# A change to a kernel

A Trainium2 kernel in Tile. Each change is traced through the code before it is run; then its result is given, and at the end why.

## The inputs

From the reference program:

~~~python
D_MODEL = 1024
BATCH = 1
SEQ = 1024
DEPTH = 2
A_HEADS = 4
A_KEY_DIM = 128
A_VAL_DIM = 128
A_KEY_WIDTH = A_HEADS * A_KEY_DIM
A_WIDTH = A_HEADS * A_VAL_DIM
HGRN_CHUNK = 64
B_WIDTH = D_MODEL - A_WIDTH
B_BLOCKS = 8
B_BLOCK_DIM = B_WIDTH // B_BLOCKS
B_CONV = 4
RG_C = 8.0
C_HEADS = 16
C_HEAD_DIM = D_MODEL // C_HEADS
Q_BLOCK = 128
D_FF = 2816
FFN_CONV = 3
EPS = 1e-6
N_EVEN = (DEPTH + 1) // 2
N_ODD = DEPTH // 2
EVEN_SIZES = (A_KEY_WIDTH, A_KEY_WIDTH, A_WIDTH, A_WIDTH, B_WIDTH, B_WIDTH)
EVEN_IN = sum(EVEN_SIZES)
ODD_SIZES = (D_MODEL, D_MODEL, D_MODEL, C_HEADS)
ODD_IN = sum(ODD_SIZES)
kernel_name = 'hybrid_hgrn2_rglru_fox_convffn'
_drawn_inputs = setup_inputs
def setup_inputs(seed: int = 0) -> dict:
    key = jax.random.key(seed)
    ks = jax.random.split(key, 20)
    f32 = jnp.float32
    nrm = jax.random.normal
    a0 = jax.random.uniform(ks[11], (N_EVEN, B_WIDTH), f32, 0.9 ** (1.0 / RG_C), 0.999 ** (1.0 / RG_C))
    return {
        'x': nrm(ks[0], (BATCH, SEQ, D_MODEL), f32),
        'norm_gains': 1.0 + 0.1 * nrm(ks[1], (DEPTH, 4, D_MODEL), f32),
        'even_w_in': nrm(ks[2], (N_EVEN, D_MODEL, EVEN_IN), f32) * D_MODEL ** -0.5,
        'hgrn_lb_logits': 0.1 * nrm(ks[3], (DEPTH + 1, A_KEY_WIDTH), f32),
        'hgrn_norm': 1.0 + 0.1 * nrm(ks[4], (N_EVEN, A_WIDTH), f32),
        'rg_conv_w': nrm(ks[5], (N_EVEN, B_CONV, B_WIDTH), f32) * B_CONV ** -0.5,
        'rg_conv_b': 0.01 * nrm(ks[6], (N_EVEN, B_WIDTH), f32),
        'rg_wa': nrm(ks[7], (N_EVEN, B_BLOCKS, B_BLOCK_DIM, B_BLOCK_DIM), f32) * B_BLOCK_DIM ** -0.5,
        'rg_ba': 0.01 * nrm(ks[8], (N_EVEN, B_WIDTH), f32),
        'rg_wx': nrm(ks[9], (N_EVEN, B_BLOCKS, B_BLOCK_DIM, B_BLOCK_DIM), f32) * B_BLOCK_DIM ** -0.5,
        'rg_bx': 0.01 * nrm(ks[10], (N_EVEN, B_WIDTH), f32),
        'rg_lambda': jnp.log(a0) - jnp.log1p(-a0),
        'even_w_out': nrm(ks[12], (N_EVEN, A_WIDTH + B_WIDTH, D_MODEL), f32) * (A_WIDTH + B_WIDTH) ** -0.5,
        'odd_w_in': nrm(ks[13], (N_ODD, D_MODEL, ODD_IN), f32) * D_MODEL ** -0.5,
        'fox_f_bias': jax.random.uniform(ks[14], (N_ODD, C_HEADS), f32, 1.0, 5.0),
        'odd_w_out': nrm(ks[15], (N_ODD, D_MODEL, D_MODEL), f32) * D_MODEL ** -0.5,
        'ffn_w_up': nrm(ks[16], (DEPTH, D_MODEL, 2 * D_FF), f32) * D_MODEL ** -0.5,
        'ffn_conv_w': nrm(ks[17], (DEPTH, FFN_CONV, 2 * D_FF), f32) * FFN_CONV ** -0.5,
        'ffn_conv_b': 0.01 * nrm(ks[18], (DEPTH, 2 * D_FF), f32),
        'ffn_w_down': nrm(ks[19], (DEPTH, D_FF, D_MODEL), f32) * D_FF ** -0.5,
    }
def setup_inputs(seed=0):
    import zlib
    import numpy as np
    out = dict(_drawn_inputs(seed))
    spreads = {}
    factors = {'hgrn_lb_logits': 8.0, 'rg_ba': 34.946, 'rg_bx': 25.755, 'ffn_conv_b': 4.76}
    for name, (base, spread) in spreads.items():
        noise = np.random.default_rng([zlib.crc32(name.encode()), seed]).standard_normal(out[name].shape)
        drawn = base * np.exp(spread * noise) if base else spread * noise
        out[name] = __import__('jax').numpy.asarray(drawn.astype(out[name].dtype))
    for name, factor in factors.items():
        out[name] = (out[name] * factor).astype(out[name].dtype)
    return out
~~~

## The kernel

This version passes the check below. Parts that the changes do not touch are left out, as marked.

~~~python
from contextlib import ExitStack
import concourse.bass as bass
import concourse.tile as tile
from concourse import mybir
from concourse.masks import make_identity
from concourse._compat import with_exitstack
F32 = mybir.dt.float32
F32R = mybir.dt.float32r
I32 = mybir.dt.int32
BF16 = mybir.dt.bfloat16
U8 = mybir.dt.uint8
AF = mybir.ActivationFunctionType
ALU = mybir.AluOpType
AX = mybir.AxisListType
PSUM = bass.MemoryType.PSUM
DRAM = bass.MemoryType.DRAM
P = 128
D = 1024
T = 1024
KT = D // P
HT = 512
NH = T // HT
DFF = 2816
FT = DFF // P
EPS = 1e-6
NEG = -3.0e38
NSLOT = 23
NHALF = 11
KEY_STEPS, SCORE_STEPS, GATE_STEPS, MIX_STEPS, OUT_STEPS = 26, 8, 14, 20, 20
NORM_STEPS, DOWN_NORM_STEPS, TURN_STEPS = (36, 46), (32, 42), 2
ROOT, SPREAD = (5, 4), (7, 7)
PASSES = ((0, 1), (2, 3)), ((0, 1), (2,), (3,))
@with_exitstack
def hybrid_kernel(
    ctx: ExitStack,
    tc: tile.TileContext,
    x: bass.AP,
    x_cols: bass.AP,
    gains: bass.AP,
    gain_cols: bass.AP,
    vecs: bass.AP,
    conv: bass.AP,
    fox_bias: bass.AP,
    w_first: bass.AP,
    w_mix: bass.AP,
    w_gates: bass.AP,
    w_out0: bass.AP,
    w_qkv: bass.AP,
    w_forget: bass.AP,
    w_out1: bass.AP,
    w_up: bass.AP,
    w_down: bass.AP,
    out: bass.AP,
):
    nc = tc.nc
    act, dve, pe, pool = nc.scalar, nc.vector, nc.tensor, nc.gpsimd
    const = ctx.enter_context(tc.tile_pool(name="const", bufs=1))
    dram = ctx.enter_context(tc.tile_pool(name="dram", bufs=1, space=DRAM))
    hpool = ctx.enter_context(tc.tile_pool(name="hpool", bufs=4))
    spool = ctx.enter_context(tc.tile_pool(name="spool", bufs=NSLOT))
    mpool = ctx.enter_context(tc.tile_pool(name="mpool", bufs=NHALF))
    rawp = ctx.enter_context(tc.tile_pool(name="rawp", bufs=3))
    wp = ctx.enter_context(tc.tile_pool(name="wp", bufs=4))
    small = ctx.enter_context(tc.tile_pool(name="small", bufs=3))
    psp = ctx.enter_context(tc.tile_pool(name="psp", bufs=2, space=PSUM))
    low = [False]
    def slot(name, shape=(P, D), dt=F32):
        return spool.tile(list(shape), dt, tag="s4", name=name)
    def half_slot(name, shape=(P, HT), dt=F32):
        return mpool.tile(list(shape), dt, tag="s2", name=name)
    def bank(name):
        return psp.tile([P, HT], F32, tag="b4", name=name, bufs=4)
    def pj():
        return psp.tile([P, HT], F32, tag="pj", name="pj")
    def tr():
        return psp.tile([P, 4, P], F32, tag="tr", name="tr")
    x_rows = [x[0, t * P : (t + 1) * P, :] for t in range(8)]
    out_rows = [out[0, t * P : (t + 1) * P, :] for t in range(8)]
    mids = [
        [dram.tile([P, D], F32, tag=f"mid{i}_{t}", name=f"mid{i}_{t}") for t in range(8)]
        for i in range(3)
    ]
    ident = const.tile([P, P], F32, name="ident")
    make_identity(nc, ident)
    later = []
    def after(n, fn):
        later.append([n, fn])
    def run_later(force=False):
        for it in later:
            it[0] -= 1
        while later:
            due = [it for it in later if force or it[0] <= 0]
            if not due:
                break
            for it in due:
                later.remove(it)
                it[1]()
    def rsqrt(v, n, tagp):
        y = small.tile([P, n], F32, tag=f"ry{n}", name=f"ry_{tagp}")
        c = small.tile([P, n], F32, tag=f"rc{n}", name=f"rc_{tagp}")
        dve.tensor_scalar(
            out=y.bitcast(I32), in0=v.bitcast(I32), scalar1=-0.5, scalar2=float(0x5F3759DF),
            op0=ALU.mult, op1=ALU.add,
        )
        for _ in range(3):
            dve.tensor_tensor(out=c, in0=y, in1=y, op=ALU.mult)
            dve.scalar_tensor_tensor(out=c, in0=c, scalar=-0.5, in1=v, op0=ALU.mult, op1=ALU.mult)
            dve.scalar_tensor_tensor(out=y, in0=c, scalar=1.5, in1=y, op0=ALU.add, op1=ALU.mult)
        return y
    def log1p_into(o, e, tmp, tmp2):
        dve.tensor_scalar(out=tmp, in0=e, scalar1=2.0, scalar2=None, op0=ALU.add)
        dve.reciprocal(out=tmp, in_=tmp)
        dve.tensor_tensor(out=tmp, in0=tmp, in1=e, op=ALU.mult)
        dve.tensor_tensor(out=tmp2, in0=tmp, in1=tmp, op=ALU.mult)
        dve.tensor_scalar(out=o, in0=tmp2, scalar1=1.0 / 15.0, scalar2=None, op0=ALU.mult)
        for n in (13, 11, 9, 7, 5, 3):
            dve.scalar_tensor_tensor(out=o, in0=o, scalar=1.0 / n, in1=tmp2, op0=ALU.add, op1=ALU.mult)
        dve.scalar_tensor_tensor(out=o, in0=o, scalar=1.0, in1=tmp, op0=ALU.add, op1=ALU.mult)
    def load_split(src, a, alloc=None):
        b = HT // a
        raw = rawp.tile([P, a, b], F32, tag="raw", name="raw")
        nc.sync.dma_start(out=raw, in_=src)
        if alloc is None:
            hl = wp.tile([P, 2, a, b], F32R, tag="hl", name="hl")
        else:
            hl = alloc([P, 2, a, b])
        act.copy(hl[:, 0], raw)
        (pool if low[0] else dve).tensor_tensor(out=hl[:, 1], in0=raw, in1=hl[:, 0].bitcast(F32), op=ALU.subtract)
        return hl
    def split(hi, lo, src):
        act.copy(hi, src)
        dve.tensor_tensor(out=lo, in0=src, in1=hi.bitcast(F32), op=ALU.subtract)
    def mm3(o, wh, wl, xh, xl, start, stop):
        pe.matmul(o, wh, xh, start=start, stop=False)
        pe.matmul(o, wh, xl, start=False, stop=False)
        pe.matmul(o, wl, xh, start=False, stop=stop)
    def load_cols(w, alloc=None):
        return [load_split(w[i].rearrange("p (k c) -> p k c", k=4), 4, alloc) for i in range(2)]
    def proj_steps(o, wt, h, half):
        hh, hl = h[half]
        for k in range(KT):
            w = wt[k // 4]
            mm3(o, w[:, 0, k % 4], w[:, 1, k % 4], hh[:, k, :], hl[:, k, :], k == 0, k == KT - 1)
            yield
    def proj_cols(o, wt, h, half):
        for _ in proj_steps(o, wt, h, half):
            run_later()
    def new_half(i):
        return tuple(hpool.tile([P, KT, HT], F32R, tag="hT", name=f"h{s}{i}") for s in "hl")
    def new_h():
        return [new_half(i) for i in range(NH)]
    def gain_bcast(l, i):
        gs = []
        for n in range(2):
            g = half_slot(f"gain{l}{i}")
            nc.gpsimd.dma_start(out=g, in_=gains[l, i, n * HT : (n + 1) * HT].partition_broadcast(P))
            gs.append(g)
        return gs
    def root(a, b):
        nv, y, c = (small.tile([P, 1], F32, tag=f"r{t}", name=f"r{t}") for t in "vyc")
        dve.tensor_scalar(out=a, in0=a, scalar1=D * EPS, scalar2=None, op0=ALU.add)
        dve.tensor_scalar(out=nv, in0=b, scalar1=a, scalar2=-0.5 / D, op0=ALU.add, op1=ALU.mult)
        dve.tensor_scalar(
            out=y.bitcast(I32), in0=nv.bitcast(I32), scalar1=-0.5, scalar2=float(0x5F3759DF - 2**30 - 2**22),
            op0=ALU.mult, op1=ALU.add,
        )
        for _ in range(3):
            dve.tensor_scalar(out=c, in0=y, scalar1=y, scalar2=nv, op0=ALU.mult, op1=ALU.mult)
            dve.scalar_tensor_tensor(out=y, in0=c, scalar=1.5, in1=y, op0=ALU.add, op1=ALU.mult)
        return y
    def moments(n, parts):
        if n == 1:
            return root(*parts)
        ss = small.tile([P, n], F32, tag=f"m{n}", name="ss")
        srcs = parts if isinstance(parts, list) else [parts]
        if len(srcs) == 2:
            dve.tensor_tensor(out=ss, in0=srcs[0], in1=srcs[1], op=ALU.add)
            dve.tensor_scalar(out=ss, in0=ss, scalar1=1.0 / D, scalar2=EPS, op0=ALU.mult, op1=ALU.add)
        else:
            dve.tensor_scalar(out=ss, in0=srcs[0], scalar1=1.0 / D, scalar2=EPS, op0=ALU.mult, op1=ALU.add)
        return rsqrt(ss, n, "m")
    def norm_rows(xts, g, spare=None):
        n = len(xts)
        ss = small.tile([P, n], F32, tag=f"ss{n}", name="ss")
        hts = []
        for i in range(n):
            ht = spare[i] if spare else slot("ht")
            act.activation(out=ht, in_=xts[i], func=AF.Square, accum_out=ss[:, i : i + 1])
            hts.append(ht)
# ... lines 190 to 197 left out
        return hts
    def turns(ts, hts, h):
        def turn(t, ht, q):
            hh, hl = h[t // 4]
            c0 = (t % 4) * P
            tp = tr()
            for k in range(4):
                pe.transpose(tp[:, k, :], ht[:, (4 * q + k) * P : (4 * q + k + 1) * P], ident)
            split(hh[:, 4 * q : 4 * q + 4, c0 : c0 + P], hl[:, 4 * q : 4 * q + 4, c0 : c0 + P], tp)
        return [lambda t=t, ht=ht, q=q: turn(t, ht, q) for t, ht in zip(ts, hts) for q in range(2)]
    def turn_later(ts, hts, h, n):
        for i, fn in enumerate(turns(ts, hts, h)):
            after(n + TURN_STEPS * i, fn)
    def pre_norm(ts, xts, g, h):
        hts = norm_rows(xts, g)
        turn_later(ts, hts, h, NORM_STEPS[ts[0] // 2 % 2])
    def tok_proj(half, tiles, wsrc, xsrc, gpost, dst, tail, early, passes=((0, 1, 2, 3),), beside=None, part=None, kept={}, primed=None):
        nk = len(tiles)
        ss0 = small.tile([P, 4], F32, tag="ss0", name="ss0")
        ss1 = small.tile([P, 4], F32, tag="ss1", name="ss1")
        def product(nh, acc, ks):
            for k in ks:
                w = kept[k] if nh and k in kept else load_split(wsrc(k, nh), 1)
                if beside and nh == 0:
                    beside(k)
                at = tiles[k]
                for tt, o in acc.items():
                    ah = at[:, 0, tt * P : (tt + 1) * P]
                    al = at[:, 1, tt * P : (tt + 1) * P]
                    mm3(o, ah, al, w[:, 0, 0], w[:, 1, 0], k == ks[0], k == ks[-1])
                    run_later()
        acc = {tt: bank("dn") for tt in range(4)}
        product(0, acc, range(nk))
# ... lines 231 to 235 left out
        def squares(tts):
            for tt in tts:
                y1[tt] = slot("y1")
                if part:
                    dve.tensor_tensor(out=y1[tt][:, :HT], in0=acc[tt], in1=part[tt], op=ALU.add)
                    acc[tt] = y1[tt][:, :HT]
                junk = half_slot("junk") if len(tts) == 1 else y1[tt][:, HT:]
                act.activation(out=junk, in_=acc[tt], func=AF.Square, accum_out=ss1[:, tt : tt + 1])
        def gains(tts):
            for tt in tts:
                dve.tensor_tensor(out=y1[tt][:, HT:], in0=acc[tt], in1=gpost[1], op=ALU.mult)
        def load_res(tt):
            xt = slot("xt")
            nc.sync.dma_start(out=xt, in_=xsrc[4 * half + tt])
            return xt
        res, rest = {}, []
        for ps in passes:
            if part:
                acc = dict(enumerate([pj(), pj()] + [tr().rearrange("p a b -> p (a b)") for _ in range(2)]))
                product(1, acc, [nk - 1])
            else:
                acc = {tt: bank("dn") for tt in ps}
                product(1, acc, sorted(range(nk), key=lambda k: (k + 0.5 if k < len(kept) else (k - len(kept) + 0.7) * nk / (nk - len(kept)))))
            if early:
                squares(ps)
                if primed and ps == passes[-1]:
                    primed()
                if primed:
                    res = {tt: load_res(tt) for tt in ps}
                gains(ps)
            for n in range(0, len(ps), 2):
                tts = ps[n : n + 2]
                xts, spare = [], []
                last = len(tts) == 1
                if not early:
                    squares(tts)
                if last:
                    gains(tts)
                cols = slice(tts[0], tts[-1] + 1)
                rs = moments(len(tts), [ss0[:, cols], ss1[:, cols]])
                if not early and not last:
                    gains(tts)
                for i, tt in enumerate(tts):
                    xt = res.pop(tt) if tt in res else load_res(tt)
                    y, r = y1[tt], rs[:, i : i + 1]
                    for cs, src in ((slice(0, HT), y0[tt]), (slice(HT, D), y[:, HT:])):
                        dve.scalar_tensor_tensor(
                            out=y[:, cs], in0=src, scalar=r, in1=xt[:, cs], op0=ALU.mult, op1=ALU.add
                        )
                    if len(tts) == 1:
                        nc.scalar.dma_start(out=dst[4 * half + tt][:, :HT], in_=y[:, :HT])
                        nc.sync.dma_start(out=dst[4 * half + tt][:, HT:], in_=y[:, HT:])
                    else:
                        nc.sync.dma_start(out=dst[4 * half + tt], in_=y)
                    xts.append(y)
# ... lines 291 to 295 left out
    def tail_to(hn, g):
        return lambda ts, xts, _: pre_norm(ts, xts, g, hn)
    def ffn(l, h, xsrc, dst, tail, primed=None):
        gpost = gain_bcast(l, 3)
        cw = cws[l]
        for half in range(NH):
# ... lines 302 to 335 left out
            if half == 0:
                tok_proj(half, acts, wsrc, xsrc, gpost, dst, tail, True)
                continue
            nroom = 4 if l else 2
            room = [hpool.tile([P, 4, 2, 1, HT], F32R, tag="hT", name="wk") for _ in range(nroom)]
            kept = {}
            def keep(k):
                if k < 4 * nroom:
                    kept[k] = load_split(wsrc(k, 1), 1, lambda shape: room[k // 4][:, k % 4])
            tok_proj(half, acts, wsrc, xsrc, gpost, dst, tail, l == 0, passes=PASSES[l], beside=keep, kept=kept, primed=primed)
    fgc = const.tile([P, 3, 4], F32, name="fgc")
    hvec = const.tile([P, 16], F32, name="hvec")
    vec = const.tile([P, 48], F32, name="vec")
    gcol = const.tile([P, KT], F32, name="gcol")
    sph = const.tile([P, 4], F32, name="sph")
    spn = const.tile([P, 4], F32, name="spn")
    cws = [const.tile([P, 4, 2 * FT], F32, name=f"cw{l}") for l in range(2)]
    ones = const.tile([P, P], F32, name="ones")
    fb = const.tile([16, 1], F32, name="fb")
    halo = const.tile([P, 2 * FT, 2], F32, name="halo")
    rh = const.tile([P, 4, 3], F32, name="rh")
    mask = const.tile([P, 4, P], U8, name="mask")
    cmask = const.tile([P, P], U8, name="cmask")
    negs = const.tile([P, P], F32, name="negs")
# ... lines 360 to 362 left out
    def mixer_vectors():
        lbv = vec[:, 0:12].rearrange("p (r h) -> p r h", r=3)
        mx = small.tile([P, 4], F32, tag="mx", name="mx", bufs=1)
        dve.tensor_tensor(out=mx, in0=lbv[:, 0], in1=lbv[:, 1], op=ALU.max)
        dve.tensor_tensor(out=mx, in0=mx, in1=lbv[:, 2], op=ALU.max)
        ex = small.tile([P, 3, 4], F32, tag="ex", name="ex", bufs=1)
        for i in range(3):
            dve.tensor_tensor(out=ex[:, i], in0=lbv[:, i], in1=mx, op=ALU.subtract)
        act.activation(out=ex, in_=ex, func=AF.Exp)
        dve.tensor_tensor(out=mx, in0=ex[:, 0], in1=ex[:, 1], op=ALU.add)
        dve.tensor_tensor(out=mx, in0=mx, in1=ex[:, 2], op=ALU.add)
        dve.reciprocal(out=mx, in_=mx)
        dve.tensor_tensor(out=mx, in0=ex[:, 0], in1=mx, op=ALU.mult)
        for i, (a, b) in enumerate(((0.5, 0.5), (-0.5, 0.5), (0.5, -0.5))):
            dve.tensor_scalar(out=fgc[:, i], in0=mx, scalar1=a, scalar2=b, op0=ALU.mult, op1=ALU.add)
        for dst, src in ((hg, vec[:, 12:16]), (rba, vec[:, 36:40]), (rbx, vec[:, 40:44])):
            dve.tensor_scalar(out=dst, in0=src, scalar1=0.5, scalar2=None, op0=ALU.mult)
    def decay_vectors():
        lam = vec[:, 44:48]
        e = small.tile([P, 4], F32, tag="se", name="se", bufs=1)
        a1 = small.tile([P, 4], F32, tag="sa", name="sa", bufs=1)
        a2 = small.tile([P, 4], F32, tag="sb", name="sb", bufs=1)
        dve.scalar_tensor_tensor(out=e, in0=lam, scalar=-1.0, in1=lam, op0=ALU.mult, op1=ALU.min)
        act.activation(out=e, in_=e, func=AF.Exp)
        log1p_into(sph, e, a1, a2)
        dve.tensor_scalar(out=a1, in0=lam, scalar1=-1.0, scalar2=0.0, op0=ALU.mult, op1=ALU.max)
        dve.scalar_tensor_tensor(out=sph, in0=sph, scalar=2.0, in1=a1, op0=ALU.mult, op1=ALU.add)
        dve.tensor_scalar(out=sph, in0=sph, scalar1=4.0, scalar2=None, op0=ALU.mult)
        dve.tensor_scalar(out=spn, in0=sph, scalar1=-1.0, scalar2=None, op0=ALU.mult)
# ... lines 392 to 394 left out
    def masks():
        mtmp = half_slot("mtmp", (P, 2, 64))
        pool.memset(mtmp, 1.0)
        pool.affine_select(
            out=mtmp, in_=mtmp, pattern=[[64, 2], [1, 64]], compare_op=ALU.is_ge, fill=0.0,
            base=0, channel_multiplier=-1,
        )
        pool.affine_select(
            out=mtmp, in_=mtmp, pattern=[[-64, 2], [0, 64]], compare_op=ALU.is_ge, fill=0.0,
            base=0, channel_multiplier=1,
        )
        for i in range(4):
            dve.tensor_copy(mask[:, i, :], mtmp.rearrange("p a b -> p (a b)"))
        for z in scz:
            pool.memset(z, 0.0)
    vals = [[slot("v", (P, 2, HT)) for _ in range(2)] for _ in range(NH)]
    def value(hd, half, i):
        return vals[half][i // 2][:, i % 2, hd * P : (hd + 1) * P]
    def hgrn_blocks(hd):
        tiles = {}
        c0, c1, n1 = (fgc[:, i, hd : hd + 1] for i in range(3))
        prev = [None]
        def both(nm):
            if nm not in tiles:
                tiles[nm] = slot(nm, (P, NH, HT))
            return tiles[nm]
        def forget(half, o):
            fg = both("fg")[:, half]
            scaled(fg, o, half)
            act.activation(out=fg, in_=fg, func=AF.Tanh, scale=0.5)
            if half:
                decays()
        def decays():
# ... lines 428 to 441 left out
            def turn(half):
                kT = tr()
                for i in range(4):
                    pe.transpose(kT[:, i, :], both("kh")[:, half, i * P : (i + 1) * P], ident)
                act.copy(both("kt")[:, half], kT.rearrange("p a b -> p (a b)"))
            for half in range(NH):
                after(KEY_STEPS + 2 * half, lambda half=half: turn(half))
        def query(half, o):
            q, y = both("q")[:, half], half_slot("s")
            scaled(y, o, half)
            act.activation(out=q, in_=y, func=AF.Tanh, scale=0.5)
            dve.scalar_tensor_tensor(out=q, in0=q, scalar=1.0, in1=y, op0=ALU.add, op1=ALU.mult)
            dve.scalar_tensor_tensor(out=q, in0=q, scalar=0.5, in1=both("fg")[:, half], op0=ALU.mult, op1=ALU.mult)
        def gate(half, o):
            sg = both("sg")[:, half]
            scaled(sg, o, half)
            act.activation(out=sg, in_=sg, func=AF.Tanh, scale=0.5)
            after(SCORE_STEPS, lambda: scores(half))
        def scores(half):
            fg, k1, q, kt = (both(nm)[:, half] for nm in ("fg", "k1", "q", "kt"))
# ... lines 462 to 476 left out
            for n in range(8):
# ... lines 478 to 482 left out
                if prev[0] is None:
                    dve.tensor_copy(s, u)
                else:
                    dve.scalar_tensor_tensor(
                        out=s, in0=prev[0], scalar=fg[:, 64 * n + 63 : 64 * n + 64], in1=u,
                        op0=ALU.mult, op1=ALU.add,
                    )
                prev[0] = s
            after(8, lambda: combine(half, states))
        def combine(half, states):
            q, sg, sc = both("q")[:, half], both("sg")[:, half], scz[half]
# ... lines 494 to 507 left out
            ss = small.tile([P, 4], F32, tag="ss4", name="ss4")
# ... lines 509 to 512 left out
            def finish():
# ... lines 514 to 524 left out
                )
            after(OUT_STEPS, finish)
        return [(4 + hd, forget), (hd, query), (12 + hd, gate)]
    hs = {}
    def rg_x(c):
        cc = slice(c, c + 1)
        bdw = const.tile([P, 2, P], F32, tag="bdw", name="bdw")
        nc.gpsimd.dma_start(out=bdw, in_=w_gates[c].rearrange("p (a b) -> p a b", a=2))
        xfs, gas, gxs, ws = (slot(n, (P, NH, HT)) for n in ("xf", "ga", "gx", "w"))
        def conv(half, o):
            xf, y = xfs[:, half], half_slot("s")
# ... lines 536 to 548 left out
            if not half:
                dve.tensor_copy(rh[:, c, :], o[:, HT - 3 :])
            after(GATE_STEPS, lambda: gates(half))
        def gates(half):
            for gts, w, bias in ((gas, bdw[:, 0], rba), (gxs, bdw[:, 1], rbx)):
# ... lines 554 to 556 left out
            if not half:
                return
            ra, ix, a, w = (t.rearrange("p h c -> p (h c)") for t in (gas, gxs, xfs, ws))
            dve.scalar_tensor_tensor(out=ix, in0=ix, scalar=1.0, in1=a, op0=ALU.add, op1=ALU.mult)
            act.activation(out=a, in_=ra, func=AF.Exp, scale=spn[:, cc], bias=spn[:, cc])
# ... lines 562 to 566 left out
            dve.tensor_tensor_scan(ix, a, w, 0.0, ALU.mult, ALU.add)
            hs[c] = gxs
        return [(16 + c, conv)]
    def rg_y(c):
        def gelu(half, o):
            gy = half_slot("s")
            scaled(gy, o, half)
            act.activation(out=gy, in_=gy, func=AF.Gelu_apprx_tanh)
            def finish():
                dve.tensor_tensor(out=gy, in0=gy, in1=hs[c][:, half], op=ALU.mult)
                m = mix[4 + c][half] = slot("mix", (P, 2, HT), F32R)
                split(m[:, 0], m[:, 1], gy)
            after(MIX_STEPS, finish)
        return [(20 + c, gelu)]
    def block(evac, halves, wt, new=pj):
        for half in halves:
            o = new()
            for _ in proj_steps(o, wt, h, half):
                run_later()
            evac(half, o)
    rb = slot("rb", (P, NH, HT))
    def scaled(y, o, half):
        dve.tensor_tensor(out=y, in0=o, in1=rb[:, half], op=ALU.mult)
    def load_x(half, k, acc):
        xr = half_slot("xr")
        nc.sync.dma_start(out=xr, in_=x_cols[k * P : (k + 1) * P, half * HT : (half + 1) * HT])
        hh, hl = h[half]
        g = gcol[:, k : k + 1]
        act.mul(hh[:, k, :], xr, g)
        dve.scalar_tensor_tensor(
            out=hl[:, k, :], in0=xr, scalar=g, in1=hh[:, k, :].bitcast(F32), op0=ALU.mult, op1=ALU.subtract
        )
        if k == 0:
            act.activation(out=acc, in_=xr, func=AF.Square)
            return
        act.activation(out=xr, in_=xr, func=AF.Square)
        (dve if half else pool).tensor_tensor(out=acc, in0=acc, in1=xr, op=ALU.add)
    def root_squares(half, acc):
        st = tr()
        for t in range(4):
            pe.matmul(st[:, t, 0:2], acc[:, t * P : (t + 1) * P], ones[:, 0:2], start=True, stop=True)
        ss = small.tile([P, 4], F32, tag="rx", name="rx")
        dve.tensor_scalar(out=ss, in0=st[:, :, 0], scalar1=1.0 / D, scalar2=EPS, op0=ALU.mult, op1=ALU.add)
        rs = rsqrt(ss, 4, "x")
        for t in range(4):
            dve.tensor_scalar(
                out=acc[:, t * P : (t + 1) * P], in0=ident, scalar1=rs[:, t : t + 1], scalar2=None, op0=ALU.mult
            )
        def spread():
            o = tr().rearrange("p a b -> p (a b)")
            pe.matmul(o, ones, acc, start=True, stop=True)
            act.copy(rb[:, half], o)
        return rs, spread
    nc.scalar.dma_start(out=gcol, in_=gain_cols)
    pool.memset(ones, 1.0)
    rst = half_slot("rst", (P, HT), BF16)
    pool.memset(rst, 1.0)
    pool.memset(rst.rearrange("p (n c) -> p n c", c=64)[:, :, 0:1], 0.0)
    order = [(hgrn_blocks, hd) for hd in range(4)]
    order += [(fn, c) for c in range(4) for fn in (rg_x, rg_y)]
    with tc.manual_schedule(engines={nc.tensor.engine, nc.sync.engine}):
        accs = [half_slot("acc") for _ in range(NH)]
        ws = []
        for k in range(KT):
            ws.append(load_split(w_first[k].unsqueeze(1), 1, lambda s: slot("w0", s, F32R)))
            load_x(0, k, accs[0])
        nc.sync.dma_start(out=vec, in_=vecs)
        for half in range(NH):
            outs = [pj() if half and t < 2 else bank("py") for t in range(4)]
            hh, hl = h[half]
            for k in range(KT):
                for t, o in enumerate(outs):
                    xh, xl = (a[:, k, t * P : (t + 1) * P] for a in (hh, hl))
                    mm3(o, xh, xl, ws[k][:, 0, 0], ws[k][:, 1, 0], k == 0, k == KT - 1)
                if k == ROOT[half]:
                    rs, spread = root_squares(half, accs[half])
                    if not half:
                        for k2 in range(KT):
                            load_x(1, k2, accs[1])
                if k == SPREAD[half]:
                    spread()
            if SPREAD[half] == 8:
                spread()
            if not half:
                mixer_vectors()
                masks()
            for t, o in enumerate(outs):
                act.mul(vals[half][t // 2][:, t % 2], o, rs[:, t : t + 1])
        for fn, i in order:
            if fn is hgrn_blocks and i == 1:
                for l in range(2):
                    nc.gpsimd.dma_start(out=cws[l], in_=conv[l].rearrange("p (j f) -> p j f", j=4))
                nc.gpsimd.dma_start(out=fb, in_=fox_bias)
                decay_vectors()
            for col, evac in fn(i):
                block(evac, range(NH), load_cols(w_mix[col]), (lambda: bank("py")) if fn is rg_y or evac.__name__ == "query" else pj)
        run_later(True)
    manual = ExitStack()
    manual.enter_context(tc.manual_schedule(engines={nc.tensor.engine}))
    h2 = new_h()
    gpost = gain_bcast(0, 1)
    tail = tail_to(h2, gain_bcast(0, 2))
    for half in range(NH):
        tok_proj(
            half, [mix[k][half] for k in range(8)],
            lambda k, nh: w_out0[k * P : (k + 1) * P, nh * HT : (nh + 1) * HT].unsqueeze(1),
            x_rows, gpost, mids[0], tail, half == 0,
        )
    h3 = [new_half(0)]
    od = [[dram.tile([P, HT], F32, tag=f"od{j}_{i}", name=f"od{j}_{i}") for i in range(NH)] for j in range(8)]
    qa = dram.tile([16, 4, T], F32, tag="qa", name="qa")
    ka = dram.tile([16, 4, T], F32, tag="ka", name="ka")
    zd = dram.tile([16, T], F32, tag="zd", name="zd")
    gs = {}
    def gate_setup():
        segs = slot("segs", (P, 8, P))
        gs["seg"] = [segs[:, i, :] for i in range(8)]
        gs["crs"] = slot("crs", (P, 5, P), F32R)
        pfx = gs["seg"][6]
        prefix = pfx.rearrange("p (a b) -> p a b", b=8)
        wf = gs["wf"] = slot("wf", (P, KT, P), F32R)
        wr = rawp.tile([P, KT, 16], F32, tag="raw", name="wfr")
        nc.sync.dma_start(out=wr, in_=w_forget.rearrange("p (k c) -> p k c", k=KT))
        pool.memset(wf.bitcast(F32), 0.0)
        split(wf[:, :, 0:16], wf[:, :, 32:48], wr)
        pool.memset(prefix, 1.0)
        pool.affine_select(
            out=prefix, in_=prefix, pattern=[[8, 16], [1, 8]], compare_op=ALU.is_gt, fill=0.0,
            base=0, channel_multiplier=-1,
        )
        pool.affine_select(
            out=prefix, in_=prefix, pattern=[[-8, 16], [0, 8]], compare_op=ALU.is_ge, fill=0.0,
            base=0, channel_multiplier=1,
        )
        onr = gs["crs"][:, 4, :]
        pool.tensor_copy(onr, ones)
        for dst, r0 in ((qa, 0), (ka, 2)):
            for i in range(2):
                nc.sync.dma_start(out=dst[:, r0 + i, :].rearrange("h (s c) -> h s c", c=P), in_=onr.bitcast(F32))
    def gate_logits(half):
        wf = gs["wf"]
        o = pj()
        hh, hl = h3[half]
        for k in range(KT):
            pe.matmul(o, wf[:, k, :], hh[:, k, :], start=(k == 0), stop=False)
            pe.matmul(o, wf[:, k, :], hl[:, k, :], start=False, stop=(k == KT - 1))
        zt = half_slot("zt", (16, HT))
        act.copy(zt, o[32:48, :])
        dve.scalar_tensor_tensor(out=zt, in0=o[0:16, :], scalar=fb, in1=zt, op0=ALU.add, op1=ALU.add)
        nc.sync.dma_start(out=zd[:, half * HT : (half + 1) * HT], in_=zt)
    def gate_sums():
        z, e, s1, s2, ls = gs["seg"][:5]
        nc.sync.dma_start(out=z, in_=zd.rearrange("h (s c) -> (h s) c", c=P))
        dve.scalar_tensor_tensor(out=e, in0=z, scalar=-1.0, in1=z, op0=ALU.mult, op1=ALU.min)
        act.activation(out=e, in_=e, func=AF.Exp)
        log1p_into(ls, e, s1, s2)
        dve.tensor_scalar(out=z, in0=z, scalar1=0.0, scalar2=None, op0=ALU.min)
        dve.scalar_tensor_tensor(out=ls, in0=ls, scalar=-2.0, in1=z, op0=ALU.mult, op1=ALU.add)
        dve.tensor_tensor_scan(s1, ones, ls, 0.0, ALU.mult, ALU.add)
    def gate_rows():
# ... lines 727 to 729 left out
        offs = small.tile([P, 1], F32, tag="offs", name="offs", bufs=1)
        dve.tensor_copy(offs, off[:, 1:2])
        for n, (sign, dst, r0) in enumerate(((1.0, qa, 2), (-1.0, ka, 0))):
            dve.tensor_scalar(out=c, in0=s1, scalar1=offs, scalar2=sign, op0=ALU.add, op1=ALU.mult)
            split(crs[:, 2 * n], crs[:, 2 * n + 1], c)
# ... lines 735 to 745 left out
    bufs = {}
    def qkv_slots(par, nm):
        if (par, nm) not in bufs:
            if nm == "v":
                bufs[par, nm] = [slot("v", (P, 8, P), F32R) for _ in range(2)]
            else:
                bufs[par, nm] = [[slot(f"{nm}{n}", (P, T), F32R) for _ in range(2)] for n in range(2)]
        return bufs[par, nm]
    MINE = [slice(0, 64), slice(64, 128)]
    def evac_q(j, half, o):
        cs = slice(half * HT, (half + 1) * HT)
        q1, q2 = proj[j]["q"]
        for i in range(2):
            mine, oth = MINE[i], MINE[1 - i]
            act.mul(q1[i][mine, cs], o[mine, :], 0.125)
            nc.sync.dma_start(out=q1[i][oth, cs].bitcast(F32), in_=q1[i][mine, cs].bitcast(F32))
            dve.scalar_tensor_tensor(
                out=q2[i][0:64, cs], in0=o[mine, :], scalar=0.125,
                in1=q1[i][mine, cs].bitcast(F32), op0=ALU.mult, op1=ALU.subtract,
            )
    def evac_k(j, half, o):
        cs = slice(half * HT, (half + 1) * HT)
        k1, k2 = proj[j]["k"]
        for i in range(2):
            mine, oth = MINE[i], MINE[1 - i]
            act.copy(k1[i][mine, cs], o[mine, :])
            nc.sync.dma_start(out=k2[i][0:64, cs].bitcast(F32), in_=k1[i][mine, cs].bitcast(F32))
            dve.tensor_tensor(
                out=k1[i][oth, cs], in0=o[mine, :], in1=k1[i][mine, cs].bitcast(F32), op=ALU.subtract
            )
    def evac_v(j, half, o):
# ... lines 777 to 779 left out
        def finish():
            t = tr() if j == 7 else pj().rearrange("p (a b) -> p a b", b=P)
            for i in range(4):
                pe.transpose(t[:, i, :], vT[:, i * P : (i + 1) * P], ident)
            kb = slice(4 * half, 4 * half + 4)
            for i in range(2):
                mine, oth = MINE[i], MINE[1 - i]
                split(vs[i][:, kb, mine], vs[i][:, kb, oth], t[:, :, mine])
            if half:
                proj[j]["ready"] = True
        after(4, finish)
    EVAC = {"q": evac_q, "k": evac_k, "v": evac_v}
    COL = {"q": 0, "k": 8, "v": 16}
    def project(j, order):
        pr = proj[j] = {"ready": False, "scores": False}
        ws = {}
        def fetch(nm):
            alloc = None
            if j == 0 and nm == "v":
                alloc = lambda shape: slot("w0", shape, F32R)
            ws[nm] = load_cols(w_qkv[COL[nm] + j], alloc)
            pr[nm] = qkv_slots(j % 2, nm)
        if j == 0:
# ... lines 803 to 805 left out
        for nm, half in order:
            if nm not in ws:
                fetch(nm)
            o = bank("pr") if j == 0 and nm == "q" else pj()
            for _ in proj_steps(o, ws[nm], h3, half):
                run_later()
                yield
            EVAC[nm](j, half, o)
            if nm == "k" and half:
                pr["scores"] = True
                if j:
                    aug(j)
    def aug(j):
        for nm, src in (("q", qa), ("k", ka)):
            for i in range(2):
                nc.sync.dma_start(out=proj[j][nm][1][i][64:68, :].bitcast(F32), in_=src[2 * j + i])
    GORD = [(0, 0), (1, 3), (0, 1), (1, 2), (1, 1), (0, 2), (1, 0), (0, 3)]
    GLAST = [(0, 0), (1, 1), (1, 0), (0, 1), (1, 3), (0, 2), (1, 2), (0, 3)]
    LOOK, LOOKLAST = 3, 6
    def attention():
        groups = [(j, i, g4) for j in range(8) for i, g4 in (GORD if j < 7 else GLAST)]
        units, pieces = [], []
        for gi, (j, i, g4) in enumerate(groups):
            first = len(units)
            units += [(gi, u) for u in range(g4 + 1)]
            for b in (2 * g4, 2 * g4 + 1):
                for c0 in range(0, (b + 1) * P, HT):
                    pieces.append([first - (LOOK if j < 7 else LOOKLAST), gi, b, c0])
        nxt, cnt = 10**9, 0
        for pc in reversed(pieces):
            st_ = min(pc[0], nxt)
            if st_ == nxt and cnt == 2:
                st_ -= 1
            cnt = cnt + 1 if st_ == nxt else 1
            nxt = pc[0] = st_
        prs = [{} for _ in groups]
        outs = {}
        pend = []
        def score(gi, b, c0):
            j, i, g4 = groups[gi]
            q1, q2 = (proj[j]["q"][n][i] for n in range(2))
            k1, k2 = (proj[j]["k"][n][i] for n in range(2))
# ... lines 848 to 850 left out
            if c0 == 0:
                st["nm"] = small.tile([P, 2], F32, tag="nm", name="nm", bufs=6)
                st["sm"] = small.tile([P, 2], F32, tag="sm", name="sm", bufs=6)
                st["p"] = slot("pl") if b >= 4 else half_slot("ps")
            nm, sm, p = st["nm"], st["sm"], st["p"]
            n = min(HT, nk - c0)
# ... lines 857 to 861 left out
                dve.copy_predicated(lg[:, n - P : n], cmask, negs)
            x0 = c0 // HT
            dve.tensor_reduce(
                out=nm[:, x0 : x0 + 1], in_=lg[:, :n], axis=AX.X, op=ALU.max, negate=True
            )
            lgs = st["lgs"]
            lgs.append((lg, n, cs))
            if c0 + n < nk:
                return
            if len(lgs) == 2:
                dve.tensor_tensor(out=nm[:, 0:1], in0=nm[:, 0:1], in1=nm[:, 1:2], op=ALU.min)
            for x0, (lg, n, cs) in enumerate(lgs):
                act.activation(
                    out=p[:, cs], in_=lg[:, :n], func=AF.Exp, bias=nm[:, 0:1], accum_out=sm[:, x0 : x0 + 1]
                )
            if len(lgs) == 2:
                dve.tensor_tensor(out=sm[:, 0:1], in0=sm[:, 0:1], in1=sm[:, 1:2], op=ALU.add)
            dve.reciprocal(out=sm[:, 0:1], in_=sm[:, 0:1])
            dve.tensor_scalar(out=p[:, :nk], in0=p[:, :nk], scalar1=sm[:, 0:1], scalar2=None, op0=ALU.mult)
        def turn_unit(gi, u):
            j, i, g4 = groups[gi]
            pr = [prs[gi][2 * g4 + e2]["p"] for e2 in range(2)]
            last = u == g4
            t = tr().rearrange("p a b -> p (a b)")
            kb = 2 * u
            for e2 in range(2):
                pe.transpose(t[:, e2 * P : e2 * P + P], pr[e2][:, kb * P : kb * P + P], ident)
            n = 256
            for e2 in ((1,) if last else (0, 1)):
                pe.transpose(t[:, n : n + P], pr[e2][:, kb * P + P : kb * P + 2 * P], ident)
                n += P
            pt = [half_slot("pt", (P, HT), F32R) for _ in range(2)]
            split(pt[0][:, :n], pt[1][:, :n], t[:, :n])
            return gi, u, pt, n
        def weigh_unit(gi, u, pt, n):
            j, i, g4 = groups[gi]
            v = proj[j]["v"][i]
            mine, oth = MINE[i], MINE[1 - i]
            last = u == g4
            kb = 2 * u
            if u == 0:
                outs[gi] = bank("o")[:, :256]
            o = outs[gi]
            for s in range(2):
                pe.matmul(
                    o, v[:, kb, :], pt[s][:, 0:256], start=(u == 0 and s == 0), stop=False,
                    skip_group_check=True,
                )
            oc = o[:, 128:256] if last else o
            for s in range(2):
                pe.matmul(
                    oc, v[:, kb + 1, :], pt[s][:, 256:n], start=False, stop=(last and s == 1),
                    skip_group_check=True,
                )
            if last:
                ot = half_slot("ot", (P, 256))
                act.copy(ot[mine, :], o[oth, :])
                dve.tensor_tensor(out=ot[mine, :], in0=o[mine, :], in1=ot[mine, :], op=ALU.add)
                c0 = 256 * (g4 % 2)
                nc.sync.dma_start(out=od[j][g4 // 2][mine, c0 : c0 + 256], in_=ot[mine, :])
        at = 0
        for n in range(len(units) + 1):
            while at < len(pieces) and pieces[at][0] <= n:
                _, gi, b, c0 = pieces[at]
                at += 1
                yield groups[gi][0], "s", n
                score(gi, b, c0)
            if n < len(units):
                yield groups[units[n][0]][0], "t", n
                pend.append(turn_unit(*units[n]))
            if len(pend) == 2 or n == len(units):
                yield groups[pend[0][0]][0], "w", n
                weigh_unit(*pend.pop(0))
    ms = [[None] * 8 for _ in range(NH)]
    part = []
    EARLY = 2
    def load_mix(half, j):
        m = ms[half][j] = slot("m1", (P, 2, HT), F32R)
        oj = rawp.tile([P, HT], F32, tag="raw", name="oj")
        nc.sync.dma_start(out=oj, in_=od[j][half])
        act.copy(m[:, 0], oj)
        pool.tensor_tensor(out=m[:, 1], in0=oj, in1=m[:, 0].bitcast(F32), op=ALU.subtract)
    def out1(k, nh):
        return w_out1[k * P : (k + 1) * P, nh * HT : (nh + 1) * HT].unsqueeze(1)
    def early_out():
        turns = [(t0, k) for t0 in (0, 2) for k in range(7)]
        ready = []
        def fetch():
            t0, k = turns[len(ready)]
            if t0 == 0:
                load_mix(0, k)
            ready.append(load_split(out1(k, 1), 1))
        for _ in range(EARLY):
            fetch()
        for n, (t0, k) in enumerate(turns):
            if k == 0:
                acc = [pj() for _ in range(2)]
            if len(ready) < len(turns):
                fetch()
            w, m = ready[n], ms[0][k]
            for i in range(2):
                ah, al = (m[:, e, (t0 + i) * P : (t0 + i + 1) * P] for e in range(2))
                mm3(acc[i], ah, al, w[:, 0, 0], w[:, 1, 0], k == 0, k == 6)
                yield
            if k == 6:
                y = slot("part", (P, 2, HT))
                for i in range(2):
                    act.copy(y[:, i], acc[i])
                    part.append(y[:, i])
    def fill():
        for j in range(1, 8):
            yield from project(j, [(nm, half) for nm in "qkv" for half in range(NH)])
        for _ in early_out():
            run_later()
            yield
    filler = fill()
    done = [0]
    def more(n=1):
        for _ in range(n):
            if next(filler, 0) == 0:
                return False
            done[0] += 1
        return True
    first = project(0, [(nm, half) for half in range(NH) for nm in "qkv"])
    g3 = gain_bcast(1, 0)
    def tail_attention(ts, xts, spare):
        hts = norm_rows(xts, g3, spare)
        if ts[0] < 4:
            turn_later(ts, hts, h3, DOWN_NORM_STEPS[ts[0] // 2])
            return None
        def turn():
            if ts[0] == 4:
                low[0] = True
                gate_setup()
                h3.append(new_half(1))
            ahead, between = ((6, 2), (10, 0))[ts[0] // 6]
            for _ in range(ahead):
                next(first)
            for fn in turns(ts, hts, h3):
                fn()
                for _ in range(between):
                    next(first)
            if ts[0] == 6:
                gate_logits(0)
        return turn
    ffn(0, h2, mids[0], mids[1], tail_attention, lambda: next(first))
    gate_logits(1)
    gate_sums()
    for _ in first:
        pass
    run_later(True)
    gate_rows()
    aug(0)
    more(12)
    first_turn = True
    credit, rate, cur = 0.0, 0.0, -1
    for j, kind, n in attention():
        pos = n - 20 * (n // 20)
        if n // 20 > cur:
            cur = n // 20
            rate = max((48 * (cur + 1) if cur < 7 else 374) - done[0], 0) / 54.0
        credit += rate if pos < 17 else (0.75 if cur < 7 else rate)
        while credit >= 1.0:
            credit -= 1.0
            more()
        if kind == 't' and first_turn:
            first_turn = False
            more(6)
        while j not in proj or not proj[j]["ready" if kind == "w" else "scores"]:
            if not more():
                break
    while more():
        pass
    run_later(True)
    low[0] = False
    h4 = new_h()
    gpost = gain_bcast(1, 1)
    tail = tail_to(h4, gain_bcast(1, 2))
    load_mix(0, 7)
    for half in range(NH):
        tok_proj(
            half, ms[half], out1, mids[1], gpost, mids[2], tail, half == 0,
            beside=(lambda k: load_mix(1, k)) if half == 0 else None,
            part=part if half == 0 else None,
        )
    ffn(1, h4, mids[2], out_rows, lambda *_: None)
    manual.close()
_INS = [
    "x", "x_cols", "gains", "gain_cols", "vecs", "conv", "fox_bias", "w_first", "w_mix", "w_gates", "w_out0", "w_qkv",
    "w_forget", "w_out1", "w_up", "w_down",
]
_OUTS = [((1, 1024, 1024), "float32")]
def _layout(inputs):
    import numpy as np
    a = {k: np.asarray(v) for k, v in inputs.items()}
    x = a["x"]
    w0, w1, up = a["even_w_in"][0], a["odd_w_in"][0], a["ffn_w_up"]
    def blocks(w):
        lead, n = w.shape[:-2], w.shape[-1]
        w = w.reshape(*lead, 2, 4, P, n // P, P)
        d = len(lead)
        return w.transpose(*range(d), d + 3, d, d + 2, d + 1, d + 4).reshape(*lead, n // P, 2, P, 4 * P)
    rows = [
        a["hgrn_lb_logits"], a["hgrn_norm"], a["rg_conv_w"][0], a["rg_conv_b"], a["rg_ba"], a["rg_bx"],
        a["rg_lambda"],
    ]
    gates = np.zeros((4, P, 2, P), x.dtype)
    for n, w in enumerate((a["rg_wa"][0], a["rg_wx"][0])):
        for i in range(8):
            r = slice(64 * (i % 2), 64 * (i % 2) + 64)
            gates[i // 2, r, n, r] = w[i]
    conv = np.concatenate([a["ffn_conv_w"], a["ffn_conv_b"][:, None]], 1)
    return {
        "x": x,
        "x_cols": x[0].T,
        "gains": a["norm_gains"],
        "gain_cols": a["norm_gains"][0, 0].reshape(KT, P).T,
        "vecs": np.concatenate([r.reshape(-1, P) for r in rows]).T,
        "conv": conv.reshape(2, 4, 2 * FT, P).transpose(0, 3, 1, 2).reshape(2, P, 8 * FT),
        "fox_bias": a["fox_f_bias"].T,
        "w_first": w0[:, 2 * HT : 3 * HT].reshape(KT, P, HT),
        "w_mix": blocks(w0),
        "w_gates": gates.reshape(4, P, 2 * P),
        "w_out0": a["even_w_out"][0],
        "w_qkv": blocks(w1[:, : 3 * D]),
        "w_forget": w1[:, 3 * D :].reshape(KT, P, 16).transpose(1, 0, 2).reshape(P, KT * 16),
        "w_out1": a["odd_w_out"][0],
        "w_up": blocks(up),
        "w_down": a["ffn_w_down"],
    }
def kernel(**inputs):
# ... lines 1093 to 1100 left out
    for name in _INS:
        a = _np.ascontiguousarray(laid[name])
        arrays[f"in_{name}_dram"] = a
        args.append(nc.dram_tensor(f"in_{name}_dram", a.shape, _mybir.dt.from_np(a.dtype), kind="ExternalInput").ap())
    for i, (shape, dtype) in enumerate(_OUTS):
        dt = _mybir.dt.from_np(_np.dtype(dtype))
        args.append(nc.dram_tensor(f"out_{i}_dram", shape, dt, kind="ExternalOutput").ap())
    with _tile.TileContext(nc) as tc:
        hybrid_kernel(tc, *args)
    r = _run(nc, [arrays], core_ids=[0])
    got = tuple(r.results[0][f"out_{i}_dram"] for i in range(len(_OUTS)))
    return got[0]
~~~

## The check

Each version is built for the chip and then run in the instruction-level simulator with its race detector on. The run must end, and the outputs must be finite and agree with the reference within bounds. A version can fail by a data race, a semaphore race, a deadlock, NaN or inf, wrong values, a read of memory that it has not written, or a refusal by the build. The simulator fills memory that was never written with NaN and refuses most reads of bytes that still belong to an earlier tile. Tile gives a tile its slot at its first write; tiles of one tag take their slots in the order in which the code first writes them, while other ready work may be reordered; a deadlock over slots is found when the kernel is built. The race detector takes semaphore waits and drains, with what follows from them, as order. Queue order serves between TensorE's matmuls and transposes, except in the row-tile case below; on another engine it does not order a compute instruction's write after an earlier compute instruction's read, whatever the distance. It also counts as data races, when nothing orders them, two engines on one PSUM bank and 32-partition quadrant, reads included; two matmuls from different row tiles of one tiling mode into one bank and quadrant; and two Pool instructions in which different Q7 cores both read or both write the same 16 partitions, the cores being counted from each operand's start partition. A wait on an engine's compute instruction covers its earlier compute instructions. Most reads of SBUF or PSUM bytes last written under another tensor's name are refused, padding included.

## Change 1, to the kernel above

~~~diff
--- before.py
+++ after.py
@@ -28,7 +28,9 @@
 NHALF = 11
 KEY_STEPS, SCORE_STEPS, GATE_STEPS, MIX_STEPS, OUT_STEPS = 26, 8, 14, 20, 20
 NORM_STEPS, DOWN_NORM_STEPS, TURN_STEPS = (36, 46), (32, 42), 2
-ROOT, SPREAD = (5, 4), (7, 7)
+ROOT, SPREAD = (4, 9), (24, 14)
+VORDER = [(k, range(4)) for k in range(KT)], [(k, ts) for ts in ((0, 1), (2, 3)) for k in range(KT)]
+LAG = 4
 PASSES = ((0, 1), (2, 3)), ((0, 1), (2,), (3,))
 @with_exitstack
 def hybrid_kernel(
@@ -634,19 +636,17 @@
         for half in range(NH):
             outs = [pj() if half and t < 2 else bank("py") for t in range(4)]
             hh, hl = h[half]
-            for k in range(KT):
-                for t, o in enumerate(outs):
+            for n, (k, ts) in enumerate(VORDER[half]):
+                for t in ts:
                     xh, xl = (a[:, k, t * P : (t + 1) * P] for a in (hh, hl))
-                    mm3(o, xh, xl, ws[k][:, 0, 0], ws[k][:, 1, 0], k == 0, k == KT - 1)
-                if k == ROOT[half]:
+                    mm3(outs[t], xh, xl, ws[k][:, 0, 0], ws[k][:, 1, 0], k == 0, k == KT - 1)
+                    run_later()
+                if n == ROOT[half]:
                     rs, spread = root_squares(half, accs[half])
                     if not half:
                         for k2 in range(KT):
                             load_x(1, k2, accs[1])
-                if k == SPREAD[half]:
-                    spread()
-            if SPREAD[half] == 8:
-                spread()
+                    after(SPREAD[half], spread)
             if not half:
                 mixer_vectors()
                 masks()
@@ -929,7 +929,7 @@
             if n < len(units):
                 yield groups[units[n][0]][0], "t", n
                 pend.append(turn_unit(*units[n]))
-            if len(pend) == 2 or n == len(units):
+            while len(pend) == LAG or (n == len(units) and pend):
                 yield groups[pend[0][0]][0], "w", n
                 weigh_unit(*pend.pop(0))
     ms = [[None] * 8 for _ in range(NH)]
@@ -1019,7 +1019,7 @@
         pos = n - 20 * (n // 20)
         if n // 20 > cur:
             cur = n // 20
-            rate = max((48 * (cur + 1) if cur < 7 else 374) - done[0], 0) / 54.0
+            rate = max((48 * (cur + 1) if cur < 7 else 374) - done[0], 0) / 65
         credit += rate if pos < 17 else (0.75 if cur < 7 else rate)
         while credit >= 1.0:
             credit -= 1.0
~~~

### Trace

1. The diff, hunk by hunk.
 - Constants: `ROOT` and `SPREAD` change. `VORDER` gives the order of (k, token tiles) for the value projection. `LAG = 4` is new.
 - Value projection: loops over `VORDER[half]`, calls `run_later()` after each `mm3`, and queues `spread` by `after(SPREAD[half], spread)`. It touches the PSUM tags "pj", "b4", "tr", and the tiles `accs` and `rb`.
 - `attention`: the `weigh_unit` pop starts at `LAG` pending units, with a drain at the end. It touches the "pt" tiles (tag "s2", 11 slots), the "tr" banks (2) and the "o" banks (tag "b4", 4).
 - `rate`: the divisor goes from 54.0 to 65.

2. Value order. Half 0 is k = 0..7 with four tiles each. Half 1 is tiles 0,1 over k = 0..7, then tiles 2,3. Each `outs[t]` is its own bank and meets k = 0 first and k = 7 last, so start and stop fall correctly. No two groups share a bank. This closes on `k == 0, k == KT - 1`.

3. Does `spread` come before the first reader of `rb`? Half 0 queues it at n = 4, after that trip's run_later calls. Trips 5, 6 and 7 give 12 decrements, and half 1 gives 12 more by n = 5, so it fires there.
 Half 1 queues its own at n = 9. Trips 10..15 give 12 decrements, and the next two come from `block`'s `proj_steps`. The first `evac` follows eight steps, so `act.copy(rb[:, half], o)` precedes `scaled` in both halves.
 The function object is handed over by value, so the rebinding of `spread` in half 1 does no harm. `rs` of half 0 is read by `act.mul(vals...)` before half 1 rebinds it.

4. Does root see a full `acc`? For half 0 all eight `load_x(0, k, ...)` are in the code before the loop. For half 1 all eight `load_x(1, k2, ...)` are issued at half 0's n = 4. Closed. The "tr" uses (st, o) are each evacuated by their own readers.

5. `rate / 65` slows the filler. The loop `while j not in proj or not proj[j]["ready" ...]` still calls `more()` until the needed projection exists. The values do not depend on it.

6. `LAG`. Each `turn_unit` makes `pt = [half_slot("pt", ...) for _ in range(2)]`, freed after that unit's `weigh_unit`. The code order at trip n is now: scores, turn n, weigh n-3. Before, it was turn n, weigh n-1. The same tag "s2" also holds `half_slot("ps")` for every query block b < 4, from its score until its last turn. Question: can 11 slots carry this?

7. An ordinary j, from `GORD`. First units are 0,1,5,7,10,12,15,16. Working the pieces loop backwards at two per step: (0,1) is scored at 2, (1,1) at 7, (0,2) at 8..9, (1,0) at 11, (0,3) at 12..13, and the next (0,0) at 16.
 The worst place is n = 11: ps of (1,1) and (1,0) make 4, pending pt of units 8, 9, 10 make 6, total 10. Unit 11's transposes then free the two ps of (1,1) before its pt is needed. With one evac_v tile (its allocation is left out) this is at most about 11. No failure follows here.

8. The last j = 7 uses `GLAST` and `LOOKLAST = 6`. Count n relative to its first unit. First units are (0,0):0, (1,1):1, (1,0):3, (0,1):4, (1,3):6, (0,2):10, (1,2):13, (0,3):16. Backwards: (1,3) base 0 gives 0,0,-1,-1; (0,1) gives -2,-2; (1,0) gives -3,-3; (1,1) gives -5,-5; (0,0) gives -6,-6.
 All four early groups have g4 of 0 or 1, so b < 4, and each takes two "ps" tiles. Call them A (0,0), B (1,1), C (1,0), D (0,1). Their first releases come with turn 0 for A, turn 2 for B, turn 3 for C and turn 5 for D. From n = -2 to turn 0 they need 8 slots together.

9. Run the trips. Units -8..-6 are j = 6 (0,2), -5 is (1,0), -4..-1 are (0,3), whose p tiles are "pl" in the other pool.
 - After n = -4: live A 2, B 2, pt of -6, -5, -4 = 6; total 10.
 - n = -3: C's first tile takes slot 11, its second waits. Turn -3 transposes into a "tr" bank; weigh -6 frees 2, so C completes (total 10). pt[0] of -3 takes the eleventh; pt[1] waits, and `ot` of (0,2) queues behind it.
 - n = -2: D's scores go to lg banks; turn -2 transposes into the second "tr" bank; weigh -5 frees 2. pt[1] of -3 gets in, `ot` passes through by its DMA, D's first tile makes 11. D's second and pt of -2 wait.
 - n = -1: turn -1 takes the "tr" bank that unit -3 gave back. Weigh -4 frees 2. Live: A, B, C 6, D 1, pt of -3 2 = 9; D's second makes 10, pt[0] of -2 makes 11. pt[1] of -2 waits.

10. n = 0. `t = tr()` for turn 0 needs one of two "tr" banks. They hold units -2 and -1. Unit -2's bank is free only after `split(pt[0]..., pt[1]..., t)`, whose second write needs a slot for pt[1].
 The slots hold A 2, B 2, C 2, D 2, pt of -3 2, pt[0] of -2 1 = 11. A goes free with turn 0's transposes, B, C and D later, and pt of -3 with weigh -3, which stands after turn 0 in the code.

11. Can weigh -3 overtake turn 0? TensorE runs under `tc.manual_schedule(engines={nc.tensor.engine})`, so its instructions keep code order. Can pt of -2 be written before D? Tiles of one tag get first writes in code order, and D's scores at n = -2 precede turn -2. Stripped of the trip details, turn 0 requires 8 ps + 2 (pt -3) + 2 (pt -2) = 12 slots of 11. Any other "s2" tile from left-out lines only adds to this.

12. Cross-check with the former lag: weigh -3 stood at n = -2, before turn 0, so the need was 8 + 2 = 10. That agrees with the passing kernel and `NHALF = 11`.

13. Other effects of LAG: "o" banks. `weigh_unit` still runs units in order, so groups open one at a time in their own bank; the end drain empties `pend` with `n == len(units) and pend`. Accumulation and results would be unaltered.

14. Weighing. The value-projection hunk and the rate close. The lag produces a cycle: turn 0 waits for a "tr" bank, that bank for the pt write of unit -2, that write for an "s2" slot, and every such slot for turn 0 or a later TensorE instruction. It depends only on counts and code order, so the build should find a slot deadlock before anything runs.

Verdict before the run: it deadlocks (chance of passing: 4 in 100).

### Result

The version deadlocked.

~~~text
DeadlockException: Deadlock detected!
Tile raw_15119 (needed by I-15120, InstDMACopy from kernel.py::124) is waiting for a slot of tag 'raw' (without tag= or offset=, a tile's tag is its name) of pool 'rawp' (bufs=3); all of that tag's slots are held by oj_15093, oj_15103, oj_15115.
Tile ps_15036 (needed by I-15042, InstActivation from kernel.py::874) is waiting for a slot of tag 's2' of pool 'mpool' (bufs=11); all of that tag's slots are held by ps_14855, ps_14869, ps_14902, ps_14916, ps_14968, ps_14979, ps_15025, pt_14949, pt_14950, pt_14996, pt_14997.
If the tiles on a line above must be live at the same time, raise bufs= for their tag or give some of them another tag.
  line 1108, in kernel: with _tile.TileContext(nc) as tc:
~~~

## Trying a fix

Steps 8 to 11 name the right shortage, but the message stops before turn 0. Tag 's2' holds seven ps (A, B, C, one of D) and the pt pairs of units -4 and -3; ps_15036 is D's second. Its slot must come from weigh -4, which `LAG = 4` puts at n = -1; formerly it stood at n = -3, before D's scores. The 'raw' line shows early_out already begun: three oj tiles wait for their copies, likely behind the exp into ps_15036, and early_out's first matmul, which needs them, likely stands before weigh -4 in TensorE's order. One repair is to bring the weighs back ahead of j = 7's eight ps tiles. The last unit count is 20 and A is scored at -6, so lag 2 from -8 suffices; 11 slots then remain enough.

~~~diff
--- before.py
+++ after.py
@@ -930,5 +930,5 @@
                 yield groups[units[n][0]][0], "t", n
                 pend.append(turn_unit(*units[n]))
-            while len(pend) == LAG or (n == len(units) and pend):
+            while len(pend) >= (LAG if n < len(units) - 28 else 2) or (n == len(units) and pend):
                 yield groups[pend[0][0]][0], "w", n
                 weigh_unit(*pend.pop(0))
~~~

At n = -8 three weighs drain; after that one pair is pending between trips. D then meets six ps and one pt pair, so both its tiles fit, and turn 0 needs 10 slots of 11. Lag 4 stays for nearly all of the first seven heads, which the message had passed. The risk is the left-out vT tile and early_out, whose place shifts with the slower rate; one extra tile makes 11, which still fits. Chance of passing: 82 in 100.

The patched version passed the check.

The run confirms that lag 2 from unit -8 lifts the block and that the whole change then passes; it was not run on a chip. The patch cures the fault for the check, giving up lag 4 in the last 28 of 160 units. "The first seven heads" should read the first seven values of j, two heads each. That "early_out" closes the circle stays likely, since the lines around the scores are left out. The order on ScalarE alone does not hold back the "oj" copies: the two "raw" tiles between the three "oj" tiles had been written and released, so their copies, later in the code, had passed the exp into ps_15036.

## Why change 1 failed

Slots are handed out in code order within a tag, and `manual_schedule` keeps TensorE in code order. So the tiles that must be live before a TensorE instruction which frees one have to fit in the tag together with those whose release stands later in that order. This comes from the code and from Tile's slot rule.

Before the change, weigh n-1 stood after turn n in the same trip. One pending pair beside the eight score tiles made 10 of `NHALF = 11`, which protected these lines.

On a chip. The build stops while the instructions are being ordered, so no program exists and nothing reaches a chip.

The trace in hindsight. Right cause: steps 8 and 11, the 12 of 11 count under fixed TensorE order, decided it. The point of the jam was misplaced. Step 9, "Weigh -4 frees 2" and "D's second makes 10": the build stopped before that, with the eighth ps still waiting. Step 10's list, "D 2, pt of -3 2, pt[0] of -2 1", is therefore not the held set. Step 9's own line for n = -2 already comes to the held count, 7 ps and 4 pt. Step 14 puts the cycle at turn 0, which the build did not reach, and the trace did not follow `early_out` and its "oj" tiles in `rawp`. The patched version keeps the value-projection hunk and the divisor 65 and passes, so neither stalls the build beside the shortened lag. The evac_v allocation in step 7 rests on left-out lines.

To carry over. When a change deepens a software pipeline, count the tiles each pending unit keeps in a shared tag together with the other tiles of that tag, at the place where most must be live at once, and follow the filler instructions that stand in between on the same in-order engine.
